# A change to a kernel

A Trainium2 kernel in raw Bass. Each change is traced through the code before it is run; then its result is given, and at the end why.

## The inputs

From the reference program:

~~~python
D_MODEL = 2048
BATCH = 1
SEQ = 256
DEPTH = 2
N_EVEN = (DEPTH + 1) // 2
N_ODD = DEPTH // 2
N_MEM = 256
RMS_EPS = 1e-6
D_FF = 4 * D_MODEL
DN_HEADS = 8
DN_HEAD_DIM = 128
DN_WIDTH = DN_HEADS * DN_HEAD_DIM
DN_CONV = 3
DN_CHUNK = 64
SC_WIDTH = D_MODEL - DN_WIDTH
SC_CONV = 3
EV_IN = 4 * DN_WIDTH + 4 * DN_HEADS + 3 * SC_WIDTH
EV_OUT = DN_WIDTH + SC_WIDTH
DSA_PATTERNS = ((128, 1), (512, 4), (2048, 16))
DSA_GROUPS = len(DSA_PATTERNS)
DSA_HEADS_PER_GROUP = 4
DSA_HEAD_DIM = 128
DSA_HEADS = DSA_GROUPS * DSA_HEADS_PER_GROUP
DSA_QKV = DSA_HEADS * DSA_HEAD_DIM
DSA_OUT = DSA_HEADS_PER_GROUP * DSA_HEAD_DIM
REL_BUCKETS = 32
REL_MAX_DIST = 1024
NEG_INF = -1e30
RW_HEADS = 8
RW_HEAD_DIM = 64
RW_WIDTH = RW_HEADS * RW_HEAD_DIM
RW_DECAY_LORA = 64
RW_AAA_LORA = 64
RW_GATE_LORA = 128
RW_SPLITS = (RW_WIDTH, RW_WIDTH, RW_WIDTH, RW_DECAY_LORA, RW_DECAY_LORA, RW_AAA_LORA, RW_AAA_LORA, RW_GATE_LORA)
RW_IN = sum(RW_SPLITS)
RW_GN_EPS = 64e-5
XA_HEADS = 4
~~~

The reference program's inputs, by name, type and shape:

~~~text
x: float32 [1, 256, 2048]
mem: float32 [1, 256, 2048]
rel_bias: float32 [32, 12]
norm_mix: float32 [2, 2048]
norm_xattn: float32 [2, 2048]
norm_mem: float32 [2, 2048]
norm_ffn: float32 [2, 2048]
xa_wq: float32 [2, 2048, 512]
xa_wk: float32 [2, 2048, 512]
xa_wv: float32 [2, 2048, 512]
xa_wo: float32 [2, 512, 2048]
xa_qn: float32 [2, 128]
xa_kn: float32 [2, 128]
ffn_w1: float32 [2, 2048, 8192]
ffn_w2: float32 [2, 8192, 2048]
ev_w_in: float32 [1, 2048, 7200]
ev_w_out: float32 [1, 2048, 2048]
dn_conv: float32 [1, 3072, 3]
dn_a_log: float32 [1, 2, 8]
dn_dt_bias: float32 [1, 2, 8]
dn_norm: float32 [1, 128]
sc_conv: float32 [1, 1024, 3]
od_w_in: float32 [1, 2048, 6528]
od_w_out: float32 [1, 1024, 2048]
ca_qn: float32 [1, 128]
ca_kn: float32 [1, 128]
rw_mu: float32 [1, 1920]
rw_w0: float32 [1, 2, 512]
rw_w2: float32 [1, 2, 64, 512]
rw_a0: float32 [1, 2, 512]
rw_a2: float32 [1, 2, 64, 512]
rw_g2: float32 [1, 128, 512]
rw_k_k: float32 [1, 512]
rw_k_a: float32 [1, 512]
rw_r_k: float32 [1, 8, 64]
rw_ln_w: float32 [1, 512]
rw_ln_b: float32 [1, 512]
~~~

## The kernel

This version passes the check below. Parts that the changes do not touch are left out, as marked.

~~~python
from contextlib import ExitStack
import concourse.bass as bass
from concourse import mybir
P = 128
D = 2048
S = 256
NT = S // P
KD = D // P
RAW = 4
SPLIT = 4
AHEAD = SPLIT
UNIT = 1024
# ... lines 13 to 21 left out
MULT, ADD, SUB, MAX = ALU.mult, ALU.add, ALU.subtract, ALU.max
# ... lines 23 to 29 left out
N_BUCKETS = 32
# ... lines 31 to 41 left out
FF_TURNS = 4
FF_CHUNKS = 8
FF_UNITS = 64
GEMMS = [
    ("mem_k0", 1, 8), ("mem_v0", 1, 8), ("mem_k1", 1, 8), ("mem_v1", 1, 8),
    ("ev_qkv", 6, 8), ("ev_gate", 2, 8), ("ev_sc", 6, 8), ("ev_out", 4, 8),
    ("xa_q0", 1, 8), ("xa_o0", 4, 2), ("ffn0", FF_TURNS * FF_CHUNKS, 8),
    ("od_q", 3, 8), ("od_k", 3, 8), ("od_v", 3, 8), ("od_rw", 4, 8), ("od_out", 4, 4),
    ("xa_q1", 1, 8), ("xa_o1", 4, 2), ("ffn1", FF_TURNS * FF_CHUNKS, 8),
]
UNITS_OF = {name: units for name, _, units in GEMMS}
def gemm_starts():
    at, chunk, unit = {}, 0, 0
    for name, chunks, units in GEMMS:
        at[name] = (chunk, unit)
        chunk += chunks
        unit += chunks * units
    return at, chunk, unit
# ... lines 60 to 71 left out
def columns(table):
    at, n = {}, 0
    for name, width in table:
        at[name] = slice(n, n + width)
        n += width
    return at, n
class Chain:
    def __init__(self, engine, sem):
        self.engine, self.sem, self.n = engine, sem, 0
    def __call__(self, instruction):
        self.n += 1
        instruction.then_inc(self.sem, 1)
        self.engine.wait_ge(self.sem, self.n)
def build(nc, x_in, mem_in, stream, small, wide, masks, bias_table, rel_bias, bias_rows, x_out):
    starts, n_chunks, n_units = gemm_starts()
    C, n_const = columns(CONST_COLS)
    Q, n_param = columns(PARAM_COLS)
    WD, n_wide = columns(WIDE_COLS)
    ctx = ExitStack()
    with ctx:
        def sem(name):
            return ctx.enter_context(nc.semaphore(name))
        at = [1152]
        def place(name, shape, dtype=F32, offset=None):
            n = 4
            for d in shape[1:]:
                n *= d
            if offset is None:
                offset = at[0]
                at[0] += (n + 31) // 32 * 32
            return nc.alloc_sbuf_tensor_at(name, shape, dtype, offset=offset)
        x = place("x", [P, NT, D])
        const = place("const", [P, n_const])
        par = place("par", [P, n_param])
        mem_kT = [place(f"mem_kT{l}", [P, XA_H, S]) for l in range(2)]
        mem_v = [place(f"mem_v{l}", [P, NT, XA_H * P]) for l in range(2)]
        st = place("st", [P, 768])
        raw = place("raw", [P, RAW, BLOCK])
# ... lines 110 to 117 stand in the diff
        work = place("work", [P, WORK])
        u_hi = place("u_hi", [P, 16, S], F32R, offset=work_at)
        u_lo = place("u_lo", [P, 16, S], F32R, offset=work_at + 4 * 4096)
        ab_hi = place("ab_hi", [P, 512], F32R, offset=work_at + 4 * 16384)
        ab_lo = place("ab_lo", [P, 512], F32R, offset=work_at + 4 * 16896)
        bank = [ctx.enter_context(nc.psum_tensor(f"bank{i}", [P, 512], F32)) for i in range(8)]
        aux = bank[4:]
        def view(area, at, *shape):
            n = 1
            for d in shape:
                n *= d
            v = area[:, at:at + n]
            if len(shape) == 1:
                return v
            names = "abcd"[:len(shape)]
            return v.rearrange(f"p ({' '.join(names)}) -> p {' '.join(names)}",
                               **dict(zip(names[1:], shape[1:])))
        def W(at, *shape):
            return view(work, at, *shape)
        def H(at, *shape):
            return view(hwork, at, *shape)
        def R(at, *shape):
            return view(rwork, at, *shape)
        def four(ap):
            return ap[:, :].rearrange("p (m n) -> p m n", n=P)
        def const_of(name, i, width=P):
            return const[:, C[name].start + i * width:C[name].start + (i + 1) * width]
        ident = const[:, C["ident"]]
        ones_col = const[:, C["ones"]]
        s_load = sem("s_load")
        s_mem_in, s_x_in = sem("s_mem_in"), sem("s_x_in")
        s_raw = [sem(f"s_raw{i}") for i in range(RAW)]
        s_hi, s_lo = sem("s_hi"), sem("s_lo")
        s_used = sem("s_used")
        s_taken = [sem(f"s_taken{i}") for i in range(2)]
        s_dve, s_act, s_pool = sem("s_dve"), sem("s_act"), sem("s_pool")
        s_sq = sem("s_sq")
        s_ms = sem("s_ms")
        s_sd = sem("s_sd")
        s_rstd = sem("s_rstd")
        s_xn = sem("s_xn")
        s_tr = sem("s_tr")
        s_hTh, s_hTl = sem("s_hTh"), sem("s_hTl")
        s_mk_ms, s_mk_sd, s_mk = sem("s_mk_ms"), sem("s_mk_sd"), sem("s_mk")
        s_mk_tr, s_mkT = sem("s_mk_tr"), sem("s_mkT")
        s_xq, s_xss, s_xms, s_xsd = (sem(n) for n in ("s_xq", "s_xss", "s_xms", "s_xsd"))
# ... lines 164 to 170 stand in the diff
        iv_mt = [sem("iv_mt0"), sem("iv_mt1")]
        iv_p, iv_ps, iv_q, iv_t, iv_tt = (sem(n) for n in ("iv_p", "iv_ps", "iv_q", "iv_t", "iv_tt"))
        s_ab, s_abv, s_ax, s_sp, s_g = (sem(n) for n in ("s_ab", "s_abv", "s_ax", "s_sp", "s_g"))
        s_cv, s_silu = sem("s_cv"), sem("s_silu")
        s_dsq, s_kvt, s_kv_a, s_kv_d = sem("s_dsq"), sem("s_kvt"), sem("s_kv_a"), sem("s_kv_d")
        s_dss, s_cum, s_cumv, s_dms, s_dsd, s_dE, s_stats = (
            sem(n) for n in ("s_dss", "s_cum", "s_cumv", "s_dms", "s_dsd", "s_dE", "s_stats"))
        s_pre, s_diff, s_D, s_eg, s_AT, s_qtg, s_vb = (
            sem(n) for n in ("s_pre", "s_diff", "s_D", "s_eg", "s_AT", "s_qtg", "s_vb"))
        s_vn1, s_vn1s, s_S, s_Ss, s_kS, s_R, s_vn2, s_vn2s, s_o, s_os = (
            sem(n) for n in ("s_vn1", "s_vn1s", "s_S", "s_Ss", "s_kS", "s_R", "s_vn2", "s_vn2s", "s_o", "s_os"))
        s_oms, s_osd, s_y, s_yt, s_yT = (sem(n) for n in ("s_oms", "s_osd", "s_y", "s_yt", "s_yT"))
        s_bt_in, s_bias_m, s_bias_s, s_bias_out, s_bias_in = (
            sem(n) for n in ("s_bt_in", "s_bias_m", "s_bias_s", "s_bias_out", "s_bias_in"))
        s_neg = sem("s_neg")
        s_oss, s_oms0, s_osd0 = (sem(n) for n in ("s_oss", "s_oms0", "s_osd0"))
        s_ok, s_okt, s_okT_a, s_okT_d = (
            sem(n) for n in ("s_ok", "s_okt", "s_okT_a", "s_okT_d"))
        s_ol, s_onm, s_oexp, s_op, s_opt, s_optT, s_opv, s_oyc = (
            sem(n) for n in ("s_ol", "s_onm", "s_oexp", "s_op", "s_opt", "s_optT", "s_opv", "s_oyc"))
        s_wide, s_rw, s_rtanh, s_rwm, s_rlw0, s_lw, s_rgm, s_rgs, s_ram, s_ra, s_rvt, s_rv = (
            sem(n) for n in ("s_wide", "s_rw", "s_rtanh", "s_rwm", "s_rlw0", "s_lw", "s_rgm", "s_rgs", "s_ram", "s_ra", "s_rvt", "s_rv"))
        s_kk0, s_kksq, s_kkm, s_kkms, s_kksd, s_kk, s_kd, s_pr, s_prm, s_bon = (
            sem(n) for n in ("s_kk0", "s_kksq", "s_kkm", "s_kkms", "s_kksd", "s_kk", "s_kd", "s_pr", "s_prm", "s_bon"))
        s_rc, s_rF, s_rRA, s_rbk, s_rM, s_rMAT, s_rbt, s_rBK, s_rz1, s_rz1s = (
            sem(n) for n in ("s_rc", "s_rF", "s_rRA", "s_rbk", "s_rM", "s_rMAT", "s_rbt", "s_rBK", "s_rz1", "s_rz1s"))
        s_gms, s_gsd, s_ry, s_ryt = (sem(n) for n in ("s_gms", "s_gsd", "s_ry", "s_ryt"))
        block = ctx.enter_context(nc.Block())
        NORMS = ["mem0", "mem1", "mix0", "xattn0", "ffn0", "mix1", "xattn1", "ffn1"]
        NORM_NO = {name: i for i, name in enumerate(NORMS)}
        squares = W(8192, NT, D)
        diag = W(18944, NT, P)
        memx = W(12288, NT, D)
        dve_chain, act_chain, pool_chain = Chain(nc.vector, s_dve), Chain(nc.scalar, s_act), Chain(nc.gpsimd, s_pool)
        dve_step, act_step, pool_step = dve_chain, act_chain, pool_chain
# ... lines 206 to 217 left out
        def write_hi(act, u, turn=0):
            b = u // 2
            if u % 2 == 0:
                act.wait_ge(s_raw[b % RAW], turn * (FF_UNITS // 2 // RAW * 16) + (b // RAW + 1) * 16)
            if u >= SPLIT:
                act.wait_ge(s_used, turn * FF_UNITS + (u - SPLIT + 1))
            nc.scalar.activation(split_hi[:, u % SPLIT], raw[:, b % RAW, (u % 2) * UNIT:(u % 2 + 1) * UNIT],
                                 ACT.Copy).then_inc(s_hi, 1)
        def write_lo(dve, u, turn=0):
            b = u // 2
            dve.wait_ge(s_hi, turn * FF_UNITS + (u + 1))
# ... lines 229 to 233 left out
                write_hi(act, next_hi[0])
                next_hi[0] += 1
        def lo_upto(dve, n):
            while next_lo[0] < min(n, n_units):
                write_lo(dve, next_lo[0])
                next_lo[0] += 1
        class Gemm:
            def __init__(self, pe, name, turn=0, turns=(FF_CHUNKS, FF_UNITS)):
                self.pe, self.turn, self.turns = pe, turn, turns
                self.chunk0, self.unit0 = starts[name]
                self.per = UNITS_OF[name]
            def unit(self, n):
                u = self.unit0 + n
                self.pe.wait_ge(s_lo, self.turn * self.turns[1] + (u + 1))
                return split_hi[:, u % SPLIT], split_lo[:, u % SPLIT]
            def banks(self, c):
                g = self.chunk0 + c
                if g >= 2:
                    self.pe.wait_ge(s_taken[g % 2], self.turn * self.turns[0] + g // 2 * 2)
                return bank[2 * (g % 2):2 * (g % 2) + 2]
            def row_chunk(self, c, lhsT, k_tiles=KD, k_ready=None):
                acc = self.banks(c)
                for k in range(k_tiles):
                    if k_ready:
                        k_ready(k)
                    if k % 2 == 0:
                        w_hi, w_lo = self.unit(c * self.per + k // 2)
                    cols = slice((k % 2) * 512, (k % 2 + 1) * 512)
                    for t in range(NT):
                        x_hi, x_lo = lhsT(k, t)
                        out = acc[t][:, :]
                        nc.tensor.matmul(out, lhsT=x_hi, rhs=w_hi[:, cols], start=k == 0, stop=False)
                        nc.tensor.matmul(out, lhsT=x_hi, rhs=w_lo[:, cols], start=False, stop=False)
# ... lines 267 to 272 stand in the diff
                    for j in range(2):
                        n = c * self.per + 2 * i + j
                        w_hi, w_lo = self.unit(n)
                        used = 1
                        if (i, j) == (tiles - 1, 1) and tiles < 4:
                            used += 2 * (4 - tiles)
                            self.unit(n + used - 1)
                        for kk in range(8):
                            k = 8 * j + kk
                            if k_ready and i == 0:
                                k_ready(k)
                            cols = slice(kk * P, (kk + 1) * P)
                            out = acc[i // 2][:, (i % 2) * S:(i % 2 + 1) * S]
                            nc.tensor.matmul(out, lhsT=w_hi[:, cols], rhs=hT_hi[:, k, :], start=k == 0, stop=False)
# ... lines 287 to 292 stand in the diff
            parity = (starts[name][0] + c) % 2
            return bank[2 * parity:2 * parity + 2], s_taken[parity]
        @block.sync
        def _(sp):
            sp.dma_start(memx, mem_in.rearrange("(t p) d -> p t d", p=P)).then_inc(s_mem_in, 16)
            sp.dma_start(const[:, :], masks).then_inc(s_load, 16)
            sp.dma_start(par[:, :], small).then_inc(s_load, 16)
            def load(b, slot):
                sp.dma_start(raw[:, slot, :], stream[b]).then_inc(s_raw[slot], 16)
            for slot in range(RAW):
                load(slot, slot)
            sp.dma_start(x[:, :, :], x_in.rearrange("(t p) d -> p t d", p=P)).then_inc(s_x_in, 16)
            with sp.Fori(1, n_units // 2 // RAW) as turn:
                for slot in range(RAW):
                    sp.wait_ge(s_lo, turn * (2 * RAW) + 2 * (slot - RAW + 1))
                    load(turn * RAW + slot, slot)
            wait_chunks_taken(sp, n_chunks)
            sp.dma_start(x_out.rearrange("(t p) d -> p t d", p=P), x[:, :, :]).then_inc(s_out, 16)
            sp.wait_ge(s_out, 16)
        def pe_norm(pe, name, before=()):
            n = NORM_NO[name]
            src = norm_src(name)
            pe.wait_ge(s_xn, max(n, 1))
            for sem_, value in before:
                pe.wait_ge(sem_, value)
            for b in range(8):
                if n or b >= 4:
                    pe.wait_ge(s_hTl, 8 * n + b - 3)
                for i in range(2):
                    for t in range(NT):
                        k = 2 * b + i
                        m = nc.tensor.matmul(aux[b % 4][:, (2 * i + t) * P:(2 * i + t + 1) * P],
                                             lhsT=src[:, t, k * P:(k + 1) * P], rhs=diag[:, t, :], start=True, stop=True)
# ... lines 326 to 330 left out
        def act_norm(act, name, src, hT_free):
# ... lines 332 to 338 left out
            act.wait_ge(s_used, hT_free)
            for b in range(8):
                act.wait_ge(s_tr, 8 * n + b + 1)
                for k, v, gain in gained(name, b):
                    m = nc.scalar.activation(hT_hi[:, k, :], v, ACT.Copy, scale=gain)
                m.then_inc(s_hTh, 1)
        def dve_norm(dve, name, src, hT_free):
            n = NORM_NO[name]
            if name != "mem1":
                if n:
                    dve.wait_ge(s_tr, 8 * n)
                dve_step(nc.vector.tensor_tensor_reduce(out=squares[:, 1, :], in0=src[:, 1, :], in1=src[:, 1, :], scale=1.0,
                                                        scalar=0.0, op0=MULT, op1=ADD, accum_out=ss[:, 1:2]))
                dve.wait_ge(s_sq, max(n, 1))
                nc.vector.tensor_scalar(msq, ss, 1.0 / D, RMS_EPS, MULT, ADD).then_inc(s_ms, 1)
# ... lines 354 to 359 left out
            for b in range(8):
                dve.wait_ge(s_hTh, 8 * n + b + 1)
                for k, v, gain in gained(name, b):
                    m = nc.vector.scalar_tensor_tensor(out=hT_lo[:, k, :], in0=v, scalar=gain, in1=f32(hT_hi[:, k, :]),
                                                       op0=MULT, op1=SUB)
                m.then_inc(s_hTl, 1)
        def pe_hT(pe, name, tiles=KD):
# ... lines 367 to 376 left out
        def hT_tile(k, t):
            return hT_hi[:, k, t * P:(t + 1) * P], hT_lo[:, k, t * P:(t + 1) * P]
# ... lines 379 to 390 left out
        def take_row_chunk(act, name, c, dst):
            banks, taken = chunk_banks(name, c)
            hi_upto(act, chunk_done(name, c) + AHEAD)
            act.wait_ge(s_used, chunk_done(name, c))
            for t in range(NT):
                nc.scalar.activation(dst(t), banks[t][:, :], ACT.Copy).then_inc(taken, 1)
# ... lines 397 to 399 left out
        def act_memory_root(act, l):
            act.wait_ge(s_mk_ms, l + 1)
            _, mk_ms, mk_sd, _ = mk_st[l]
            nc.scalar.activation(mk_sd, mk_ms, ACT.Sqrt).then_inc(s_mk_sd, 1)
        def act_memory_keys(act, l):
            for b in range(2):
                act.wait_ge(s_mk_tr, 2 * l + b + 1)
                nc.scalar.activation(mem_kT[l][:, 2 * b:2 * b + 2, :], aux[2 * l + b][:, :].rearrange("p (h s) -> p h s", s=S),
                                     ACT.Copy).then_inc(s_mkT, 1)
# ... lines 409 to 411 left out
        def dve_memory_squares(dve, l):
            mk = mk_of[l]
            mk_ss, mk_ms, _, _ = mk_st[l]
# ... lines 415 to 418 left out
            nc.vector.tensor_scalar(mk_ms, mk_ss, 1.0 / P, RMS_EPS, MULT, ADD).then_inc(s_mk_ms, 1)
        def dve_memory_keys(dve, l):
            mk = mk_of[l]
            _, _, mk_sd, mk_r = mk_st[l]
# ... lines 423 to 428 left out
        def pe_cross(pe, l):
            Gemm(pe, f"xa_q{l}").column_chunk(0, k_ready=hT_ready(pe, f"xattn{l}"))
# ... lines 431 to 470 left out
        def act_cross(act, l):
            name = f"xa_q{l}"
            banks, taken = chunk_banks(name, 0)
            hi_upto(act, chunk_done(name, 0) + AHEAD)
            act.wait_ge(s_used, chunk_done(name, 0))
            act.wait_ge(s_gqk, 1)
            for b in range(2):
                v = banks[b][:, :].rearrange("p (h s) -> p h s", s=S)
                nc.scalar.activation(xq_sq[:, 2 * b:2 * b + 2, :], v, ACT.Square)
                m = nc.scalar.activation(xqT[:, 2 * b:2 * b + 2, :], v, ACT.Copy, scale=gqk[:, l:l + 1])
                m.then_inc(taken, 1)
            act.wait_ge(taken, 2 * (starts[name][0] // 2 + 1))
# ... lines 483 to 493 left out
            for n, b in enumerate(XB):
# ... lines 495 to 498 left out
                for i in range(2):
                    m = nc.scalar.activation(dst[:, i], src[:, i], ACT.Copy)
                m.then_inc(s_xpt_a, 1)
            for b in range(2):
                act.wait_ge(s_xo, 2 * l + b + 1)
                nc.scalar.activation(hT_hi[:, 2 * b:2 * b + 2, :], aux[b][:, :].rearrange("p (h s) -> p h s", s=S),
                                     ACT.Copy).then_inc(s_xoh, 1)
            for c in range(4):
                hi_upto(act, chunk_done(f"xa_o{l}", c) + AHEAD)
        def dve_cross(dve, l):
            lo_upto(dve, chunk_done(f"xa_q{l}", 0) + AHEAD)
            dve.wait_ge(s_xss, l + 1)
            nc.vector.tensor_scalar(xa_ms, aux[0][:, 0:8], 1.0 / P, RMS_EPS, MULT, ADD).then_inc(s_xms, 1)
# ... lines 512 to 514 left out
            for n, b in enumerate(XB):
                t, hp = b // 2, b % 2
                j = slice(t * XA_H + 2 * hp, t * XA_H + 2 * hp + 2)
# ... lines 518 to 521 left out
            for n, b in enumerate(XB):
                t, hp = b // 2, b % 2
                j = slice(t * XA_H + 2 * hp, t * XA_H + 2 * hp + 2)
                dve.wait_ge(s_xexp, 8 * l + 2 * n + 2)
                dve_step(nc.vector.reciprocal(xa_rs[:, j], xa_sum[:, j]))
                pv = xp[:, t, 2 * hp:2 * hp + 2, :]
                nc.vector.tensor_tensor(pv, pv, lanes(xa_rs[:, j], S), MULT).then_inc(s_xp, 1)
            for n, b in enumerate(XB):
                if b < 2:
                    continue
                dve.wait_ge(s_xpt, 4 * l + n + 1)
                dst, src = pt_out(b)
                nc.vector.tensor_copy(dst, src).then_inc(s_xpt_d, 1)
            for b in range(2):
                dve.wait_ge(s_xoh, 2 * l + b + 1)
                nc.vector.tensor_tensor(hT_lo[:, 2 * b:2 * b + 2, :], aux[b][:, :].rearrange("p (h s) -> p h s", s=S),
                                        f32(hT_hi[:, 2 * b:2 * b + 2, :]), SUB).then_inc(s_xoT, 1)
            for c in range(4):
                dve_add_to_x(dve, f"xa_o{l}", c)
        def dve_add_to_x(dve, name, c):
            banks, taken = chunk_banks(name, c)
            lo_upto(dve, chunk_done(name, c) + AHEAD)
            dve.wait_ge(s_used, chunk_done(name, c))
            for t in range(NT):
                cols = x[:, t, c * 512:(c + 1) * 512]
                nc.vector.tensor_tensor(cols, cols, banks[t][:, :], ADD).then_inc(taken, 1)
        relu = W(16384, 2, UNIT)
        usq = W(12288, 4, UNIT)
        def u_tile(k, t):
            return u_hi[:, k, t * P:(t + 1) * P], u_lo[:, k, t * P:(t + 1) * P]
        def pe_ffn(pe, l):
            pe_hT(pe, f"ffn{l}")
# ... lines 554 to 560 stand in the diff
                for c in range(4, 8):
                    mlp.row_chunk(c, u_tile, k_ready=u_ready if c == 4 else None)
        def split_in_turn(write, eng, l, c, turn, last):
            u0 = starts[f"ffn{l}"][1] + AHEAD + 8 * c
            for u in range(u0, u0 + 8):
                if not last or u + (FF_TURNS - 1) * FF_UNITS < n_units:
                    write(eng, u, turn)
        def act_ffn(act, l):
            name = f"ffn{l}"
            hi_upto(act, starts[name][1] + AHEAD)
            def one_turn(turn, last):
                for c in range(FF_CHUNKS):
# ... lines 573 to 584 stand in the diff
            run_turns(act, l, one_turn)
            next_hi[0] += FF_TURNS * FF_UNITS
        def run_turns(eng, l, one_turn):
            with eng.Fori(0, FF_TURNS - l) as turn:
                one_turn(turn, False)
            if l:
                one_turn(FF_TURNS - 1, True)
        def dve_ffn(dve, l):
            name = f"ffn{l}"
            lo_upto(dve, starts[name][1] + AHEAD)
            def one_turn(turn, last):
# ... lines 596 to 601 stand in the diff
                        continue
                    banks, taken = chunk_banks(name, c)
                    dve.wait_ge(s_used, turn * FF_UNITS + chunk_done(name, c))
                    for t in range(NT):
                        cols = x[:, t, (c - 4) * 512:(c - 3) * 512]
                        nc.vector.tensor_tensor(cols, cols, banks[t][:, :], ADD).then_inc(taken, 1)
            run_turns(dve, l, one_turn)
            next_lo[0] += FF_TURNS * FF_UNITS
        SMALL = 5
        def side_of(ap, level, right):
            size = 1 << level
            if len(ap.shape) == 3:
                return ap.rearrange("p m (n two s) -> p m n two s", two=2, s=size)[:, :, :, int(right)]
            return ap.rearrange("p (n two s) -> p n two s", two=2, s=size)[:, :, int(right)]
        def level_mask(d, level):
            i = C["level"].start + (d * LEVELS + level) * P
            return const[:, i:i + P].unsqueeze(1).broadcast_to([P, 4, P])
        def nth(group, level, d, first=0, count=LEVELS):
            return (group * count + level - first) * 2 + d + 1
        def iv_p_of(group, level, d):
            return nth(group, level, d, 1, LEVELS - 1)
        def pool_inv_mask(pool, group, AT, views, level, d):
            MT = views[3]
            n = group * LEVELS + level
            if n >= len(MT):
                before, its_level = divmod(n - len(MT), LEVELS)
                pool.wait_ge(iv_p if its_level else iv_t,
                             iv_p_of(before, its_level, d) if its_level else nth(before, 0, d))
            nc.gpsimd.tensor_tensor(MT[n % len(MT)][:, d], AT[d], level_mask(d, level), MULT).then_inc(iv_mt[d], 1)
        def pe_inv_level(pe, group, views, level, between):
            T, Tt, Pm, MT = views
            for d in range(2):
# ... lines 634 to 658 left out
        def act_inv(act, group, views, between):
            Pm = views[2]
            for level in range(1, LEVELS):
                for d in range(2):
# ... lines 663 to 665 left out
                    nc.scalar.activation(Pm[:, d], four(aux[d]), ACT.Copy).then_inc(iv_ps, 1)
# ... lines 667 to 729 left out
        def pe_even(pe):
            pe.wait_ge(s_abw, 2)
            for k in range(KD):
                hT_ready(pe, "mix0")(k)
                cols = slice(32 * k, 32 * k + 32)
                out = aux[0][0:32, 0:S]
                nc.tensor.matmul(out, lhsT=ab_hi[:, cols], rhs=hT_hi[:, k, :], start=k == 0, stop=False)
                nc.tensor.matmul(out, lhsT=ab_hi[:, cols], rhs=hT_lo[:, k, :], start=False, stop=False)
                m = nc.tensor.matmul(out, lhsT=ab_lo[:, cols], rhs=hT_hi[:, k, :], start=False, stop=k == KD - 1)
# ... lines 739 to 743 left out
            with pe.Fori(0, 3) as turn:
                for c in range(2):
                    Gemm(pe, "ev_qkv", turn, (2, 16)).column_chunk(c)
# ... lines 747 to 750 left out
            for c in range(N_SC):
                Gemm(pe, "ev_sc").column_chunk(c)
# ... lines 753 to 805 left out
        def pe_delta_pre(pe, hp, d):
# ... lines 807 to 812 left out
            for i in range(2):
                for t in range(NT):
                    h, cols = 2 * hp + i, slice((2 * i + t) * P, (2 * i + t + 1) * P)
                    tile = slice(t * P, (t + 1) * P)
                    g_col = decay_g[:, t, 8 * d + h:8 * d + h + 1].broadcast_to([P, P])
                    b_col = brk[:, t, 8 * d + h:8 * d + h + 1].broadcast_to([P, P])
                    for bk, lhsT, rhs in ((b[0], g_col, const_of("causal", 2 * d + 1)), (b[1], b_col, ident),
                                          (b[2], dn_kT[:, h, tile], dn_kT[:, h, tile]),
                                          (b[3], dn_kT[:, h, tile], dn_qT[:, h, tile])):
                        m = nc.tensor.matmul(bk[:, cols], lhsT=lhsT, rhs=rhs, start=True, stop=True)
            m.then_inc(s_pre, 1)
        def pe_delta_tail(pe, hp, step):
            Tt = dn_Tt[hp % 2]
            at = lambda d, i: slice((2 * d + i) * P, (2 * d + i + 1) * P)
# ... lines 827 to 867 left out
        def act_even(act):
            nc.scalar.activation(ab_hi[:, :], par[:, Q["ab_w"]], ACT.Copy).then_inc(s_abw, 1)
# ... lines 870 to 872 left out
            act_step(nc.scalar.activation(soft, ax, ACT.Exp, scale=-1.0))
# ... lines 874 to 879 left out
            for c in range(6):
                banks, taken = chunk_banks("ev_qkv", c)
                hi_upto(act, chunk_done("ev_qkv", c) + AHEAD)
                act.wait_ge(s_used, chunk_done("ev_qkv", c))
                if c >= 2:
                    act.wait_ge(s_cv, c - 1)
                for b in range(2):
                    nc.scalar.activation(stage[c % 2][:, 2 * b:2 * b + 2, 1:S + 1],
                                         banks[b][:, :].rearrange("p (h s) -> p h s", s=S), ACT.Copy).then_inc(taken, 1)
# ... lines 889 to 891 left out
            for c in range(2):
                banks, taken = chunk_banks("ev_gate", c)
                hi_upto(act, chunk_done("ev_gate", c) + AHEAD)
                act.wait_ge(s_used, chunk_done("ev_gate", c))
                for t in range(NT):
                    nc.scalar.activation(gate[:, t, c * 512:(c + 1) * 512], banks[t][:, :], ACT.Silu).then_inc(taken, 1)
# ... lines 898 to 900 left out
            for half in range(2):
                c = 3 * half
                banks, taken = chunk_banks("ev_sc", c)
                hi_upto(act, chunk_done("ev_sc", c) + AHEAD)
                act.wait_ge(s_used, chunk_done("ev_sc", c))
                if half:
                    wait_chunks_taken(act, starts["ev_sc"][0] + 2)
                if not half:
                    for l in range(2):
                        act_memory_keys(act, l)
                for b in range(2):
                    nc.scalar.activation(cgate[:, 2 * b:2 * b + 2, :], banks[b][:, :].rearrange("p (h s) -> p h s", s=S),
                                         ACT.Copy).then_inc(taken, 1)
                for i in (c + 1, c + 2):
                    hi_upto(act, min(chunk_done("ev_sc", i) + AHEAD, starts["ev_out"][1]))
            act.wait_ge(s_used, chunk_done("ev_sc", 5))
            nc.scalar.activation(q_sq, dn_qT, ACT.Square).then_inc(s_dsq, 1)
            for b in range(4):
                act.wait_ge(s_kvt, b + 1)
                dst = dn_k.rearrange("p t (h e) -> p t h e", e=P)[:, :, 2 * b:2 * b + 2, :]
                nc.scalar.activation(dst, bank[b][:, :].rearrange("p (t h e) -> p t h e", t=NT, e=P),
                                     ACT.Copy).then_inc(s_kv_a, 1)
# ... lines 923 to 942 left out
            nc.scalar.activation(hT_hi[:, 8:16, :], yscT, ACT.Copy).then_inc(s_ysp, 1)
            for b in range(4):
                act.wait_ge(s_yt, b + 1)
                nc.scalar.activation(hT_hi[:, 2 * b:2 * b + 2, :], aux[b][:, :].rearrange("p (h s) -> p h s", s=S),
                                     ACT.Copy).then_inc(s_ysp, 1)
# ... lines 948 to 956 left out
        def act_delta_tail(act, hp, steps):
            for step in steps:
                ready, src, dst, done = ((s_vn1, 0, vn1, s_vn1s), (s_S, 1, S1, s_Ss), (s_vn2, 3, vn2, s_vn2s))[step]
                act.wait_ge(ready, hp + 1)
                nc.scalar.activation(dst.rearrange("p d i e -> p (d i) e"), four(bank[src]), ACT.Copy).then_inc(done, 1)
        def dve_conv(dve, src, dst, name, tile0, done):
# ... lines 963 to 965 left out
            for tap, at in ((0, 0), (2, 2)):
                for i in range(4):
                    m = nc.vector.scalar_tensor_tensor(out=dst[:, i], in0=src[:, i, at:at + S],
                                                       scalar=conv_w(name, tile0 + i, tap), in1=dst[:, i],
                                                       op0=MULT, op1=ADD)
# ... lines 971 to 976 left out
        def dve_even(dve):
# ... lines 978 to 989 left out
            dve_step(nc.vector.tensor_tensor(xb, abv[:, :, 16:32], dt, ADD))
            nc.vector.scalar_tensor_tensor(out=ax, in0=xb, scalar=-1.0, in1=xb, op0=MULT, op1=MAX).then_inc(s_ax, 1)
            dve.wait_ge(s_sp, 1)
            dve_step(nc.vector.scalar_tensor_tensor(out=xb, in0=xb, scalar=0.0, in1=soft, op0=MAX, op1=ADD))
            nc.vector.scalar_tensor_tensor(out=decay_g, in0=xb, scalar=-1.0, in1=ea.unsqueeze(1).broadcast_to([P, NT, 16]),
                                           op0=MULT, op1=MULT).then_inc(s_g, 1)
            for c in range(6):
                _, taken = chunk_banks("ev_qkv", c)
                lo_upto(dve, chunk_done("ev_qkv", c) + AHEAD)
                dve.wait_ge(taken, 2 * ((starts["ev_qkv"][0] + c) // 2 + 1))
# ... lines 1000 to 1011 left out
            for half in range(2):
                c = 3 * half + 1
                banks, taken = chunk_banks("ev_sc", c)
# ... lines 1015 to 1017 left out
                dve.wait_ge(s_used, chunk_done("ev_sc", c))
                for b in range(2):
                    nc.vector.tensor_tensor(stage[0][:, 2 * b:2 * b + 2, 1:S + 1], cgate[:, 2 * b:2 * b + 2, :],
                                            banks[b][:, :].rearrange("p (h s) -> p h s", s=S), MULT).then_inc(taken, 1)
                dve.wait_ge(taken, 2 * ((starts["ev_sc"][0] + c) // 2 + 1))
                dve_conv(dve, stage[0], conv[0], "sc_conv", 4 * half, None)
                banks, taken = chunk_banks("ev_sc", c + 1)
                lo_upto(dve, min(chunk_done("ev_sc", c + 1) + AHEAD, starts["ev_out"][1]))
                dve.wait_ge(s_used, chunk_done("ev_sc", c + 1))
                for b in range(2):
                    nc.vector.tensor_tensor(yscT[:, 4 * half + 2 * b:4 * half + 2 * b + 2, :],
                                            conv[0][:, 2 * b:2 * b + 2, :],
                                            banks[b][:, :].rearrange("p (h s) -> p h s", s=S), MULT).then_inc(taken, 1)
# ... lines 1031 to 1040 left out
            nc.vector.tensor_scalar(dn_ms[:, :, 8:16], dn_ms[:, :, 8:16], 1e-6, None, ADD)
            dve.wait_ge(s_dss, 1)
            nc.vector.tensor_scalar(dn_ms[:, :, 0:8], bank[0][:, 0:16].rearrange("p (t n) -> p t n", t=NT), 1e-6, None, ADD).then_inc(s_dms, 1)
# ... lines 1044 to 1047 left out
            two = lambda v: v.rearrange("p t (d h) -> p t d h", d=2)
            dve_step(nc.vector.tensor_tensor(two(brk), two(beta), rk2, MULT))
            dve.wait_ge(s_dE, 1)
            nc.vector.scalar_tensor_tensor(out=nbe, in0=brk, scalar=-1.0, in1=ecum[:, :, 0:16], op0=MULT, op1=MULT)
            nc.vector.tensor_tensor(two(kds), two(ecum[:, :, 16:32]), rk2, MULT).then_inc(s_stats, 1)
# ... lines 1053 to 1071 left out
            nc.vector.tensor_scalar(o_ms, o_ss, 1.0 / P, RMS_EPS, MULT, ADD).then_inc(s_oms, 1)
            dve.wait_ge(s_osd, 1)
            dve_step(nc.vector.reciprocal(o_r, o_sd))
            for b in range(2):
                own = slice(4 * b, 4 * b + 4)
# ... lines 1077 to 1083 left out
            nc.vector.tensor_tensor(hT_lo[:, 8:16, :], yscT, f32(hT_hi[:, 8:16, :]), SUB).then_inc(s_yT, 1)
            for b in range(4):
                dve.wait_ge(s_ysp, b + 2)
                nc.vector.tensor_tensor(hT_lo[:, 2 * b:2 * b + 2, :], aux[b][:, :].rearrange("p (h s) -> p h s", s=S),
                                        f32(hT_hi[:, 2 * b:2 * b + 2, :]), SUB).then_inc(s_yT, 1)
# ... lines 1089 to 1092 left out
        def dve_delta_diff(dve, hp, d):
            b = pre_banks(hp, d)
            dve.wait_ge(s_pre, 2 * hp + d + 1)
            for m, t, j, _ in each_of(hp, d):
                i_ = nc.vector.scalar_tensor_tensor(out=Dm[:, d, m], in0=b[0][:, m * P:(m + 1) * P],
                                                    scalar=cum[:, t, j:j + 1], in1=const_of("neg", d), op0=SUB, op1=ADD)
            i_.then_inc(s_diff, 1)
        def dve_delta_masks(dve, hp, d):
# ... lines 1101 to 1103 left out
            for m, t, _, kh in each_of(hp, d):
                nc.vector.scalar_tensor_tensor(out=QKT[hp % 2][:, d, m], in0=b[3][:, m * P:(m + 1) * P],
                                               scalar=dn_rn[:, t, kh:kh + 1], in1=Dm[:, d, m], op0=MULT, op1=MULT)
            for m, t, _, kh in each_of(hp, d):
# ... lines 1108 to 1110 left out
        def dve_delta_R(dve, hp):
            dve.wait_ge(s_kS, hp + 1)
            dve.wait_ge(s_vb, hp + 1)
            for d in range(2):
                for i in range(2):
                    j = 8 * d + 2 * hp + i
                    m = nc.vector.scalar_tensor_tensor(out=vb2[:, d, i], in0=bank[2][:, (2 * d + i) * P:(2 * d + i + 1) * P],
                                                       scalar=nbe[:, 1 - FIRST[d], j:j + 1], in1=vb2[:, d, i],
                                                       op0=MULT, op1=ADD)
            m.then_inc(s_R, 1)
        def dve_delta_out(dve, hp):
# ... lines 1122 to 1128 left out
            own = slice(2 * hp, 2 * hp + 2)
# ... lines 1130 to 1173 left out
        def act_bias(act):
            act.dma_start(rel[0:N_BUCKETS], rel_bias).then_inc(s_bt_in, 16)
            act.dma_start(btab, bias_table.rearrange("b (g n) -> b g n", g=DSA_G)).then_inc(s_bt_in, 16)
            for g in range(DSA_G):
                act.wait_ge(s_bias_m, g + 1)
                nc.scalar.activation(brow[:, g, :], aux[g][0:DSA_HG, :], ACT.Copy).then_inc(s_bias_s, 1)
# ... lines 1180 to 1200 left out
        def pe_window(pe):
# ... lines 1202 to 1211 left out
            q.column_chunk(0)
            q.column_chunk(1)
            ssq(0)
            q.column_chunk(2)
# ... lines 1216 to 1223 left out
            for c in range(4):
                rw.column_chunk(c, tiles=3 if c == 3 else 4)
# ... lines 1226 to 1277 left out
        def act_window(act):
            act.wait_ge(s_gqk, 2)
            for c in range(3):
                banks, taken = chunk_banks("od_q", c)
                hi_upto(act, chunk_done("od_q", c) + AHEAD)
                act.wait_ge(s_used, chunk_done("od_q", c))
                if c == 2:
                    act.wait_ge(s_oss, 1)
                for b in range(2):
                    v = banks[b][:, :].rearrange("p (h s) -> p h s", s=S)
                    nc.scalar.activation(oq_sq[:, c % 2, 2 * b:2 * b + 2, :], v, ACT.Square)
                    nc.scalar.activation(oq[:, 4 * c + 2 * b:4 * c + 2 * b + 2, :], v, ACT.Copy, scale=gca).then_inc(taken, 1)
# ... lines 1290 to 1298 left out
            for c in range(4):
                banks, taken = chunk_banks("od_rw", c)
                hi_upto(act, min(chunk_done("od_rw", c) + AHEAD, starts["od_out"][1]))
                act.wait_ge(s_used, chunk_done("od_rw", c))
                if c >= 2:
                    act.wait_ge(s_rw, c)
                for b in range(2):
                    n = 1 if (c, b) == (3, 1) else 2
                    nc.scalar.activation(rstage[c % 2][:, 2 * b:2 * b + n, 1:S + 1],
                                         banks[b][:, 0:n * S].rearrange("p (h s) -> p h s", s=S), ACT.Copy).then_inc(taken, 1)
# ... lines 1309 to 1314 left out
            for b in range(0, 6, 2):
                act.wait_ge(s_okt, b + 1)
                nc.scalar.activation(okT[:, 2 * b:2 * b + 2, :], aux[b % 4][:, :].rearrange("p (h s) -> p h s", s=S),
                                     ACT.Copy).then_inc(s_okT_a, 1)
# ... lines 1319 to 1326 left out
            for n, (hg, t) in enumerate(ITEMS):
# ... lines 1328 to 1332 left out
                nc.scalar.activation(oPT[:, p, 0:4, :], four(aux[2 * p]), ACT.Copy)
                nc.scalar.activation(oPT[:, p, 4:6, :], aux[2 * p + 1][:, 0:256].rearrange("p (m s) -> p m s", s=P),
                                     ACT.Copy).then_inc(s_optT, 1)
# ... lines 1336 to 1338 left out
                nc.scalar.activation(ycT[:, hg, t * P:(t + 1) * P], bank[p][:, 0:P], ACT.Copy).then_inc(s_oyc, 1)
        def dve_window(dve):
            nc.vector.tensor_tensor(gca, par[:, Q["ca_qn"]], par[:, Q["ca_kn"]], MULT).then_inc(s_gqk, 1)
            nc.vector.tensor_scalar(mid_w, par[:, Q["rw_mu"]], -1.0, 1.0, MULT, ADD)
            nc.vector.tensor_scalar(side_w, par[:, Q["rw_mu"]], 0.5, None, MULT)
            nc.vector.tensor_scalar(one_ka, par[:, Q["rw_ka"]], -1.0, 1.0, MULT, ADD)
# ... lines 1345 to 1359 left out
            nc.vector.tensor_scalar(oms, aux[0][:, 0:24], 1.0 / P, RMS_EPS, MULT, ADD).then_inc(s_oms0, 1)
            nc.vector.tensor_scalar(kms, kss, 1.0 / P, RMS_EPS, MULT, ADD).then_inc(s_oms0, 1)
# ... lines 1362 to 1384 left out
            def scores(n):
# ... lines 1386 to 1390 left out
                for g in range(DSA_G):
                    h = g * DSA_HG + hg
                    m = nc.vector.scalar_tensor_tensor(out=osc[:, p, g, :], in0=aux[2 * p + g // 2][:, (g % 2) * S:(g % 2 + 1) * S],
                                                       scalar=orq[:, t * DSA_H + h:t * DSA_H + h + 1], in1=bias[:, t, h, :],
                                                       op0=MULT, op1=ADD)
# ... lines 1396 to 1399 left out
            for n, (hg, t) in enumerate(ITEMS):
                p = n % 2
                if n == 2:
                    for b in range(2):
                        dve.wait_ge(s_kkm, b + 1)
                        m = nc.vector.tensor_scalar(kmsT[:, 2 * b:2 * b + 2, :], bank[2 + b][:, :].rearrange("p (h s) -> p h s", s=S),
                                                    1e-6, None, ADD)
# ... lines 1407 to 1521 left out
        def pe_rwkv_pairs(pe, f, d):
# ... lines 1523 to 1527 left out
            for i in range(2):
                for t in range(NT):
                    bk = pair_banks(f, d)[2 * i + t]
                    rows = slice(64 * i, 64 * i + 64)
# ... lines 1532 to 1535 left out
        def pe_rwkv_tail(pe, f, step):
            Tt, mat, ra = rw_Tt[f % 2], MAT[f % 2], RA[f % 2]
            both = [(d, i) for d in range(2) for i in range(2)]
            at = lambda d, i: slice((2 * d + i) * RW_N, (2 * d + i + 1) * RW_N)
# ... lines 1540 to 1597 left out
        def act_rwkv(act):
            act.dma_start(wide_w, wide[:, 0:2560]).then_inc(s_wide, 16)
            for t in range(NT):
                act.wait_ge(s_rgm, t + 1)
                nc.scalar.activation(gout[:, t, :], bank[4 + t][:, :], ACT.Copy).then_inc(s_rgs, 1)
# ... lines 1603 to 1626 left out
            nc.scalar.activation(hT_hi[:, 0:4, :], ycT, ACT.Copy).then_inc(s_ysp, 1)
            act.wait_ge(s_gms, 1)
            nc.scalar.activation(gsd, gms, ACT.Sqrt).then_inc(s_gsd, 1)
            for b in range(2):
                act.wait_ge(s_ryt, b + 1)
                nc.scalar.activation(hT_hi[:, 4 + 2 * b:6 + 2 * b, :], aux[b][:, :].rearrange("p (h s) -> p h s", s=S),
                                     ACT.Copy).then_inc(s_ysp, 1)
# ... lines 1634 to 1641 left out
        def act_rwkv_tail(act, f, level):
            c4 = lambda v: v.rearrange("p d i e -> p (d i e)")
            if level == 1:
                act.wait_ge(s_rbt, f + 1)
                nc.scalar.activation(BK.rearrange("p d k c -> p (d k) c"), four(bank[2]), ACT.Copy).then_inc(s_rBK, 1)
                act.wait_ge(s_rz1, f + 1)
                nc.scalar.activation(c4(Z1), bank[3][:, 0:256], ACT.Copy).then_inc(s_rz1s, 1)
# ... lines 1649 to 1651 left out
            nc.scalar.activation(c4(dst), bank[src][:, 0:256], ACT.Copy, scale=scale).then_inc(done, 1)
        def dve_shift(dve, src, dst, tile0, n):
# ... lines 1654 to 1656 left out
            for at in (0, 2):
                for i in range(n):
                    m = nc.vector.scalar_tensor_tensor(out=dst[:, i], in0=src[:, i, at:at + S],
                                                       scalar=side_w[:, tile0 + i:tile0 + i + 1], in1=dst[:, i],
                                                       op0=MULT, op1=ADD)
# ... lines 1662 to 1664 left out
        def dve_rwkv(dve):
# ... lines 1666 to 1668 left out
            for d in range(2):
                for t in range(NT):
                    dve.wait_ge(s_rwm, 2 * d + t + 1)
                    nc.vector.tensor_tensor(lw[:, t, d, :], bank[2 * d + t][:, :], w0v[:, d], ADD).then_inc(s_rlw0, 1)
# ... lines 1673 to 1676 left out
            for d in range(2):
                for f in range(RW_F):
                    dve.wait_ge(s_ra, 4 * d + f + 1)
                    j = Q["rw_ka"].start + f
                    m = nc.vector.tensor_scalar(kdT[:, d, f, :], aT[:, d, f, :], par[:, j:j + 1], one_ka[:, f:f + 1], MULT, ADD)
# ... lines 1682 to 1685 left out
            dve_step(nc.vector.tensor_tensor(rpr, kdT[:, 0], kdT[:, 1], ADD))
# ... lines 1687 to 1721 left out
            nc.vector.tensor_scalar(gms, gvar, 1.0 / RW_N, GN_EPS, MULT, ADD).then_inc(s_gms, 1)
# ... lines 1723 to 1725 left out
            nc.vector.tensor_tensor(hT_lo[:, 0:4, :], ycT, f32(hT_hi[:, 0:4, :]), SUB).then_inc(s_yT, 1)
# ... lines 1727 to 1731 left out
            dve_step(nc.vector.tensor_tensor(Ytok[:, :, :], Ytok[:, :, :], row(1), ADD))
            dve_step(nc.vector.tensor_tensor(Ytok[:, :, :], Ytok[:, :, :], z, ADD))
            nc.vector.tensor_tensor(Ytok[:, :, :], Ytok[:, :, :], gout, MULT).then_inc(s_ry, 1)
            for b in range(2):
                dve.wait_ge(s_ysp, b + 7)
                nc.vector.tensor_tensor(hT_lo[:, 4 + 2 * b:6 + 2 * b, :], aux[b][:, :].rearrange("p (h s) -> p h s", s=S),
                                        f32(hT_hi[:, 4 + 2 * b:6 + 2 * b, :]), SUB).then_inc(s_yT, 1)
# ... lines 1739 to 1750 left out
        def dve_rwkv_pairs(dve, f, d):
            for m_ in range(4):
# ... lines 1753 to 1755 left out
                nc.vector.tensor_tensor(MAT[f % 2][:, d, m_].rearrange("p (two k) s -> p two (k s)", two=2),
                                        pair_banks(f, d)[m_][:, :].rearrange("p (two k) -> p two k", two=2),
# ... lines 1758 to 1802 left out
        HT_FREE = {"mem0": 0, "mem1": chunk_done("mem_v0", 0), "mix0": chunk_done("mem_v1", 0),
                   "xattn0": chunk_done("ev_out", 3), "ffn0": chunk_done("xa_q0", 0),
                   "mix1": chunk_done("ffn0", FF_TURNS * FF_CHUNKS - 1), "xattn1": chunk_done("od_out", 3),
                   "ffn1": chunk_done("xa_q1", 0)}
        def after(name):
            return starts[name][0] + dict((n, c) for n, c, _ in GEMMS)[name]
# ... lines 1809 to 1815 left out
        def _(pe):
# ... lines 1817 to 1834 left out
        def _(act):
# ... lines 1836 to 1854 left out
        def _(dve):
# ... lines 1856 to 1874 left out
        def _(pool):
# ... lines 1876 to 1879 left out
def constants():
# ... lines 1881 to 1901 left out
    half = N_BUCKETS // 2
    exact = half // 2
    for g, dil in enumerate(DILATIONS):
# ... lines 1905 to 1909 left out
        large = np.minimum(exact + (scaled * np.float32(half - exact)).astype(np.int32), half - 1)
        bucket = np.where(rel > 0, half, 0) + np.where(dist < exact, dist, large)
# ... lines 1912 to 1914 left out
def kernel(**inputs):
# ... lines 1916 to 1920 left out
    sc_order = [(part, half) for half in range(2) for part in (1, 2, 0)]
# ... lines 1922 to 1936 left out
    starts, _, n_units = gemm_starts()
# ... lines 1938 to 1944 left out
    for name, _, _ in GEMMS:
        u = starts[name][1]
        if name.startswith("ffn"):
            l, width = int(name[-1]), F_FF // FF_TURNS
            parts = []
            for i in range(FF_TURNS):
# ... lines 1951 to 1971 left out
    small[:, at["ab_w"]] = (a["ev_w_in"][0][:, 4 * DN_W:4 * DN_W + 4 * DN_H]
                            .reshape(KD, P, 4 * DN_H).transpose(1, 0, 2).reshape(P, 512))
# ... lines 1974 to 1998 left out
~~~

## The check

Each version is built for the chip and then run in the instruction-level simulator with its race detector on. The run must end, and the outputs must be finite and agree with the reference within bounds. A version can fail by a data race, a semaphore race, a deadlock, NaN or inf, wrong values, a read of memory that it has not written, or a refusal by the build. The simulator fills memory that was never written with NaN and refuses most reads of bytes that still belong to an earlier tile. The race detector takes semaphore waits and drains, with what follows from them, as order. Queue order serves between TensorE's matmuls and transposes, except in the row-tile case below; on another engine it does not order a compute instruction's write after an earlier compute instruction's read, whatever the distance. It also counts as data races, when nothing orders them, two engines on one PSUM bank and 32-partition quadrant, reads included; two matmuls from different row tiles of one tiling mode into one bank and quadrant; and two Pool instructions in which different Q7 cores both read or both write the same 16 partitions, the cores being counted from each operand's start partition. A wait on an engine's compute instruction covers its earlier compute instructions. Most reads of SBUF or PSUM bytes last written under another tensor's name are refused, padding included.

## Change 1, to the kernel above

~~~diff
--- before.py
+++ after.py
@@ -110,8 +110,8 @@
         split_hi = place("split_hi", [P, SPLIT, UNIT], F32R)
         split_lo = place("split_lo", [P, SPLIT, UNIT], F32R)
         hT_at = at[0]
-        hT_hi = place("hT_hi", [P, KD, S], F32R)
-        hT_lo = place("hT_lo", [P, KD, S], F32R)
+        hT = place("hT", [P, 2, KD, S], F32R)
+        hT_hi, hT_lo = hT[:, 0], hT[:, 1]
         hwork = place("hwork", [P, 2 * KD * S], offset=hT_at)
         rwork = place("rwork", [P, 2 * SPLIT * UNIT], offset=hT_at - 8 * SPLIT * UNIT)
         work_at = at[0]
@@ -164,7 +164,7 @@
         s_xlog, s_xnm, s_xexp, s_xp = sem("s_xlog"), sem("s_xnm"), sem("s_xexp"), sem("s_xp")
         s_xpt, s_xpt_a, s_xpt_d = sem("s_xpt"), sem("s_xpt_a"), sem("s_xpt_d")
         s_xo, s_xoh, s_xoT = sem("s_xo"), sem("s_xoh"), sem("s_xoT")
-        s_uh, s_u = sem("s_uh"), sem("s_u")
+        s_um, s_ur, s_uh, s_u = sem("s_um"), sem("s_ur"), sem("s_uh"), sem("s_u")
         s_ysp, s_abw = sem("s_ysp"), sem("s_abw")
         s_gqk = sem("s_gqk")
         s_out = sem("s_out")
@@ -267,6 +267,19 @@
                         m = nc.tensor.matmul(out, lhsT=x_lo, rhs=w_hi[:, cols], start=False, stop=k == k_tiles - 1)
                     if k % 2:
                         m.then_inc(s_used, 1)
+            def wide_chunk(self, c):
+                g = self.chunk0 + c
+                self.banks(c)
+                for i in range(4):
+                    out = wide_bank(g, i)[:, :].rearrange("p (two s) -> p two s", two=2)
+                    for j in range(2):
+                        w_hi, w_lo = self.unit(c * self.per + 2 * i + j)
+                        for kk in range(8):
+                            k = 8 * j + kk
+                            cols = slice(kk * P, (kk + 1) * P)
+                            nc.tensor.matmul(out, lhsT=w_hi[:, cols], rhs=hT[:, :, k, :], start=k == 0, stop=False)
+                            m = nc.tensor.matmul(out[:, 1], lhsT=w_lo[:, cols], rhs=hT_hi[:, k, :], start=False, stop=k == KD - 1)
+                        m.then_inc(s_used, 1)
             def column_chunk(self, c, tiles=4, k_ready=None):
                 acc = self.banks(c)
                 for i in range(tiles):
@@ -287,6 +300,8 @@
                             nc.tensor.matmul(out, lhsT=w_hi[:, cols], rhs=hT_lo[:, k, :], start=False, stop=False)
                             m = nc.tensor.matmul(out, lhsT=w_lo[:, cols], rhs=hT_hi[:, k, :], start=False, stop=k == KD - 1)
                         m.then_inc(s_used, used)
+        def wide_bank(g, i):
+            return bank[2 * (g % 2) + 4 * (i // 2) + i % 2]
         def chunk_done(name, c):
             return starts[name][1] + UNITS_OF[name] * (c + 1)
         def chunk_banks(name, c):
@@ -554,7 +569,7 @@
             with pe.Fori(0, FF_TURNS) as turn:
                 mlp = Gemm(pe, f"ffn{l}", turn)
                 for c in range(4):
-                    mlp.column_chunk(c)
+                    mlp.wide_chunk(c)
                 def u_ready(k):
                     if k % 4 == 0:
                         pe.wait_ge(s_u, turn * 4 + (4 * FF_TURNS * l + k // 4 + 1))
@@ -573,12 +588,15 @@
                     split_in_turn(write_hi, act, l, c, turn, last)
                     if c >= 4:
                         continue
-                    banks, taken = chunk_banks(name, c)
+                    _, taken = chunk_banks(name, c)
                     g = starts[name][0] + c
                     act.wait_ge(s_used, turn * FF_UNITS + chunk_done(name, c))
-                    for b in range(2):
-                        nc.scalar.activation(relu[:, c % 2, b * 512:(b + 1) * 512], banks[b][:, :], ACT.Relu).then_inc(taken, 1)
+                    for i in range(4):
+                        nc.scalar.activation(relu[:, c % 2, i * S:(i + 1) * S], wide_bank(g, i)[:, S:2 * S],
+                                             ACT.Copy).then_inc(s_um, 1)
                     act.wait_ge(taken, turn * FF_CHUNKS + (g // 2 + 1) * 2)
+                    nc.scalar.activation(relu[:, c % 2], relu[:, c % 2], ACT.Relu).then_inc(s_ur, 1)
+                    act.wait_ge(s_ur, turn * 4 + (4 * FF_TURNS * l + c + 1))
                     nc.scalar.activation(usq[:, c], relu[:, c % 2], ACT.Square)
                     nc.scalar.activation(u_hi[:, 4 * c:4 * c + 4, :].rearrange("p k s -> p (k s)"), relu[:, c % 2],
                                          ACT.Square).then_inc(s_uh, 1)
@@ -596,6 +614,14 @@
                 for c in range(FF_CHUNKS):
                     split_in_turn(write_lo, dve, l, c, turn, last)
                     if c < 4:
+                        g = starts[name][0] + c
+                        _, taken = chunk_banks(name, c)
+                        for i in range(4):
+                            dve.wait_ge(s_um, 4 * (turn * 4 + (4 * FF_TURNS * l + c)) + i + 1)
+                            half = relu[:, c % 2, i * S:(i + 1) * S]
+                            m = nc.vector.tensor_tensor(half, half, wide_bank(g, i)[:, 0:S], ADD)
+                            if i % 2:
+                                m.then_inc(taken, 1)
                         dve.wait_ge(s_uh, turn * 4 + (4 * FF_TURNS * l + c + 1))
                         nc.vector.tensor_tensor(u_lo[:, 4 * c:4 * c + 4, :].rearrange("p k s -> p (k s)"), usq[:, c],
                                                 f32(u_hi[:, 4 * c:4 * c + 4, :].rearrange("p k s -> p (k s)")), SUB).then_inc(s_u, 1)
~~~

### Trace

1. The hunks, in order.
 - (a) hT_hi and hT_lo become the two halves of one F32R tensor hT [P,2,KD,S]; hwork still aliases it.
 - (b) New semaphores s_um and s_ur.
 - (c) New wide_chunk: one matmul of 512 moving columns plus one of 256, into wide_bank(g,i), with s_used +1 per unit.
 - (d) wide_bank maps (g,i) to banks, taking in aux.
 - (e) pe_ffn calls wide_chunk for c = 0..3.
 - (f) ACT copies columns S:2S of each bank into relu (s_um), waits taken, applies Relu in place (s_ur), then squares.
 - (g) DVE adds columns 0:S into relu and now raises taken.

2. Placement. The old pair took 2 × 16·256·4 = 32768 bytes per partition. The new tensor takes 2·16·256·4 = 32768, so hwork, rwork and work_at do not move. hT[:, 0] is bytes 0..16383 and hT[:, 1] the rest, as before. Printed uses such as `hT_hi[:, 2 * b:2 * b + 2, :]` index an access pattern of three dims, which is the same shape. Before ffn, the norm writes every k of both halves through these views: act_norm writes hT_hi for b = 0..7 and dve_norm writes hT_lo. The wide read is therefore of bytes written under the name hT.

3. Does the wide matmul compute the right sums? `rhs=hT[:, :, k, :]` is [128,2,256], or 512 moving columns, and its output is 512 fp32, one 2 KiB bank. The moving limit and the bank limit are both met. Columns 0:256 get w_hi·hi and columns 256:512 get w_hi·lo; `out[:, 1]` adds w_lo·hi. At k = 0 the start matmul covers the whole bank. The Trainium skill's PSUM page says a first_mm clears the bits of the whole bank and sets those it writes, so the following start=False matmul on half the bank accumulates. Each i has a bank to itself, hence no second start disturbs a group.

4. The low half never receives stop=True; only out[:, 1] does, at k = 15. The same PSUM page says last_mm has no observable effect, and a synchronised read of a partial sum is allowed. Nothing printed makes the value depend on it.

5. Bank map. ffn0 starts at chunk 4+6+2+6+4+1+4 = 27; ffn1 at 27+32+17+5 = 81. Both are odd. Odd g gives banks 2,3,6,7 and even g gives 0,1,4,5. A turn adds 8 chunks, so the parity holds. Adjacent chunks share no bank; row chunks use only banks 0 to 3 by parity.

6. First use of banks 4..7. Could the ffn norm still be reading aux? pe_norm's outputs there are read by ACT, then by DVE, which raises s_hTl. `pe_hT(pe, f"ffn{l}")` comes first in pe_ffn. Its body is left out, but the old column_chunk(0) with no k_ready read all 16 tiles right after it. The last hT_lo write is also DVE's last aux read, so readiness of hT frees aux.

7. Taken counts, ffn0. c = 0, g = 27: PE needs taken[1] ≥ 26, which is the 13 odd chunks 1..25. DVE raises it at i = 1 and i = 3, to 28. ACT waits turn·8 + (27//2+1)·2 = 28. c = 2, g = 29: PE needs 28. Turn 1, c = 0: PE needs 8+26 = 34, and 17 chunks give 34. In turn 3, c = 3 has g = 30: PE needs 24+30 = 54; even chunks 0..28 before ffn0's g = 30 give 30, plus 24 for three turns. The counts agree. The removed ACT increments number two per chunk and DVE's number two.

8. Does taken also cover ACT's bank reads? DVE waits s_um ≥ i+1 before each add, so ACT's copy of bank i has completed before the DVE read that releases it. The i = 0 and i = 2 adds precede the incrementing ones on DVE, and a wait covers earlier instructions.

9. Same-bank collision between ACT and DVE. DVE reads wide_bank(g,0) after s_um 1; ACT by then reads wide_bank(g,1). For every i the two are on different banks. PE writes the other parity. ACT starts only after `s_used` reaches chunk_done, so PE has left all four banks.

10. s_um values. Turn 0, c = 0, l = 0: waits 1..4. Turn 2, c = 1: 4·9+i+1 = 37..40, after 9 chunks of 4 increments. At l = 1, turn 3, c = 3 it is 4·31+4 = 128, the total of 32·4. s_ur at that chunk is 12+16+4 = 32, also its total. Each has a single incrementing engine.

11. Relu buffer hazards. ACT copies into relu[0] at c = 2 while the squares of c = 0 read it, and queue order does not close that. At c = 1 ACT waits s_ur on its own Relu, issued after those squares, so they are covered. Turn 1's c = 0 against the squares of c = 2 is closed by the s_ur wait at c = 3; turn 1's c = 1 against c = 3 by the one at c = 0. DVE's in-place add follows ACT's copy through s_um. ACT's Relu follows DVE's add through taken, and the Square follows the Relu through s_ur.

12. Layout. Tile i now sits at i·256; formerly bank b held tiles 2b and 2b+1 at b·512. The order in u_hi's rearranged write is unchanged. Relu acts on the full sum, since ACT uses Copy before the add.

13. Deadlock? At c, DVE first writes lo units up to start+8c+11. write_hi of the last waits s_used of start+8c+8, which is exactly chunk c done. ACT then copies, DVE adds, ACT rectifies and squares, and DVE gets s_uh. PE's c+1 can start on units already split, needing taken of c−1 only. No circle forms. Units per wide chunk are 8, matching s_used.

14. Leaving the phase. PE's next aux writes follow the row chunks, whose u_ready waited s_u; that DVE increment follows the last wide_bank reads of the turn. The usq and u_hi overwrites in the next turn still follow row-chunk s_used waits and s_u.

15. Operand legality. The DVE add has one SBUF and one PSUM input with an fp32 SBUF output; the ACT copies read PSUM. The named semaphores total near 154, of the 256 on the core, of which some are reserved.

16. Forecast. The riskiest new access is the sharing of each bank by ACT's and DVE's reads, closed by `dve.wait_ge(s_um, ...)` with DVE alone raising taken. Aux reuse after the norm is closed by pe_hT. Residual doubt lies in the missing stop on the low half and in builder handling of the new views. No fault is established, so a pass is forecast.

Verdict before the run: it passes the check (chance of passing: 85 in 100).

### Result

The version passed the check. It also gave the right result on a Trainium2 chip.

## Why change 1 passed

A near version failed with a data race:

~~~text
RaceCondition: Single-core race (core 0)
READ(work_63) without proper synchronization with prior op WRITE(work_63) which is Activation instruction #550, but this READ is only synchronized with Activation instructions through #549.
Prior Instruction I-11679 : ACT Activation wait:S[s_taken1]>=R[Activation_tmp_11676] out=[dt.float32@work_63_set+16384:[[19200, 128], [1, 1024]]] in=[dt.float32@work_63_set+16384:[[19200, 128], [1, 1024]], 0, 1, 0] func=ActivationFunctionType.Relu  update:S[s_act]++1
[cut]
~~~

From that version to this one:

~~~diff
--- before.py
+++ after.py
@@ -165,5 +165,5 @@
         s_xpt, s_xpt_a, s_xpt_d = sem("s_xpt"), sem("s_xpt_a"), sem("s_xpt_d")
         s_xo, s_xoh, s_xoT = sem("s_xo"), sem("s_xoh"), sem("s_xoT")
-        s_um, s_uh, s_u = sem("s_um"), sem("s_uh"), sem("s_u")
+        s_um, s_ur, s_uh, s_u = sem("s_um"), sem("s_ur"), sem("s_uh"), sem("s_u")
         s_ysp, s_abw = sem("s_ysp"), sem("s_abw")
         s_gqk = sem("s_gqk")
@@ -596,5 +596,6 @@
                                              ACT.Copy).then_inc(s_um, 1)
                     act.wait_ge(taken, turn * FF_CHUNKS + (g // 2 + 1) * 2)
-                    act_step(nc.scalar.activation(relu[:, c % 2], relu[:, c % 2], ACT.Relu))
+                    nc.scalar.activation(relu[:, c % 2], relu[:, c % 2], ACT.Relu).then_inc(s_ur, 1)
+                    act.wait_ge(s_ur, turn * 4 + (4 * FF_TURNS * l + c + 1))
                     nc.scalar.activation(usq[:, c], relu[:, c % 2], ACT.Square)
                     nc.scalar.activation(u_hi[:, 4 * c:4 * c + 4, :].rearrange("p k s -> p (k s)"), relu[:, c % 2],
~~~

The easiest place to break is the new in-place Relu: two Squares read `relu[:, c % 2]` straight after it on the same engine. `act.wait_ge(s_ur, turn * 4 + (4 * FF_TURNS * l + c + 1))` orders them. Its target includes `turn`. For l = 0, c = 0 it is 1 on turn 0 and 5 on turn 1, when `s_ur` holds 4 until this Relu completes.

The near version used `act_step`. `Chain.__call__` waits for `self.n`, a Python number counted once while the `Fori` body is traced. Turn 0 of ffn0 can be ordered by it. From turn 1 `s_act` is already past that number, so the wait passes at once. The message fits: the prior write is I-11679, the Relu with `update:S[s_act]++1`, Activation instruction #550, and the read is ordered only through #549. The printed offset 16384 with 1024 elements is `relu[:, 0]`. The reader is not named; likely the first Square of c = 0 on turn 1.

The deciding rule, that a wait inside a runtime loop on a semaphore that is never lowered needs a target that grows with the trip, comes from the code; that the read lacked synchronization with the Relu comes from the message.

The bank hand-off holds too: ACT copies raise `s_um`, and only the DVE adds raise `taken` for these chunks.

The trace in hindsight. The forecast was right. Steps 10 and 11 decide it: `s_ur` reaches 32 by turn 3, c = 3, l = 1, and the Square follows the Relu by that wait; the same wait covers the older Squares before `relu` is reused. The trace did not contrast this with a fixed `Chain` target.

Recounted: chunk starts 27 and 81, `taken` targets 26, 28, 34 and 54, `s_um` 37..40 and 128, 154 semaphores.

Step 6 rests partly on the left-out body of `pe_hT`, step 2 on the left-out `gained`. The run settles for simulator and chip the doubts of step 16: the low half without a final stop, and the builder's handling of the `hT` views.

To carry over. When a same-engine read-after-write is added inside a `Fori` body, check that the wait's target grows with `turn` by the increments per trip; a `Chain` target is one fixed number and is already met from the second trip.
